# A change to a kernel

A Trainium2 kernel in Tile for eight cores. Each change is traced through the code before it is run; then its result is given, and at the end why.

## The inputs

From the reference program:

~~~python
D_MODEL = 1024
BATCH = 1
SEQ = 512
DEPTH = 1
HEAD_DIM = 64
NSA_HEADS = 8
NSA_KV_HEADS = 2
SWA_HEADS = 8
SWA_KV_HEADS = 2
N_HEADS = NSA_HEADS + SWA_HEADS
MIX_WIDTH = N_HEADS * HEAD_DIM
CMP_LEN = 32
CMP_STRIDE = 16
CMP_HIDDEN = 128
SEL_LEN = 64
N_SEL = 16
NSA_WINDOW = 512
NSA_Q_BLOCK = 64
SWA_WINDOW = 128
SWA_Q_BLOCK = 128
D_FF = 2816
CONV_W = 3
PLE_DIM = 256
RMS_EPS = 1e-6
NEG_INF = -1e30
FORCE_BONUS = 1e6
NSA_Q_W = NSA_HEADS * HEAD_DIM
NSA_KV_W = NSA_KV_HEADS * HEAD_DIM
NSA_GATE_W = 3 * NSA_HEADS
SWA_Q_W = SWA_HEADS * HEAD_DIM
SWA_KV_W = SWA_KV_HEADS * HEAD_DIM
IN_SPLITS = [NSA_Q_W] + [NSA_KV_W] * 6 + [NSA_GATE_W, SWA_Q_W, SWA_KV_W, SWA_KV_W]
IN_WIDTH = sum(IN_SPLITS)
IN_SPLIT_POINTS = [int(v) for v in np.cumsum(IN_SPLITS)[:-1]]
kernel_name = 'hybrid_nsa_swa_sink_convffn_block'
_drawn_inputs = setup_float32
def setup_float32(seed: int = 0) -> dict:
    key = jax.random.key(0)
    ks = jax.random.split(key, 24)
    f32 = jnp.float32
    L = DEPTH
    def nrm(k, shape, scale):
        return jax.random.normal(k, shape, f32) * scale
    def gain(k):
        return 1.0 + 0.02 * jax.random.normal(k, (L, D_MODEL), f32)
    return {
        'x': nrm(ks[0], (BATCH, SEQ, D_MODEL), 1.0),
        'p': nrm(ks[1], (DEPTH, BATCH, SEQ, PLE_DIM), 1.0),
        'attn_pre_g': gain(ks[2]),
        'w_in': nrm(ks[3], (L, D_MODEL, IN_WIDTH), D_MODEL ** -0.5),
        'cmp_pe_k': nrm(ks[4], (L, CMP_LEN, HEAD_DIM), 0.02),
        'cmp_w1_k': nrm(ks[5], (L, CMP_LEN * HEAD_DIM, CMP_HIDDEN), (CMP_LEN * HEAD_DIM) ** -0.5),
        'cmp_w2_k': nrm(ks[6], (L, CMP_HIDDEN, HEAD_DIM), CMP_HIDDEN ** -0.5),
        'cmp_pe_v': nrm(ks[7], (L, CMP_LEN, HEAD_DIM), 0.02),
        'cmp_w1_v': nrm(ks[8], (L, CMP_LEN * HEAD_DIM, CMP_HIDDEN), (CMP_LEN * HEAD_DIM) ** -0.5),
        'cmp_w2_v': nrm(ks[9], (L, CMP_HIDDEN, HEAD_DIM), CMP_HIDDEN ** -0.5),
        'sinks': nrm(ks[10], (L, SWA_HEADS), 1.0),
        'w_o': nrm(ks[11], (L, MIX_WIDTH, D_MODEL), MIX_WIDTH ** -0.5),
        'attn_post_g': gain(ks[12]),
        'mlp_pre_g': gain(ks[13]),
        'w_gate_up': nrm(ks[14], (L, D_MODEL, 2 * D_FF), D_MODEL ** -0.5),
        'conv_w': nrm(ks[15], (L, CONV_W, D_FF), CONV_W ** -0.5),
        'conv_b': nrm(ks[16], (L, D_FF), 0.01),
        'w_down': nrm(ks[17], (L, D_FF, D_MODEL), D_FF ** -0.5),
        'mlp_post_g': gain(ks[18]),
        'w_ple': nrm(ks[19], (L, PLE_DIM, D_MODEL), PLE_DIM ** -0.5),
        'w_ple_gate': nrm(ks[20], (L, D_MODEL, D_MODEL), D_MODEL ** -0.5),
    }
def setup_float32(seed=0):
    import zlib
    import numpy as np
    out = dict(_drawn_inputs(seed))
    spreads = {}
    factors = {'cmp_pe_k': 8.0,
     'cmp_pe_v': 6.058,
     'attn_post_g': 3.629,
     'mlp_pre_g': 3.42,
     'conv_b': 23.411,
     'mlp_post_g': 18.652}
    for name, (base, spread) in spreads.items():
        noise = np.random.default_rng([zlib.crc32(name.encode()), seed]).standard_normal(out[name].shape)
        drawn = base * np.exp(spread * noise) if base else spread * noise
        out[name] = __import__('jax').numpy.asarray(drawn.astype(out[name].dtype))
    for name, factor in factors.items():
        out[name] = (out[name] * factor).astype(out[name].dtype)
    return out
def setup_inputs():
    return {k: jnp.asarray(v).astype(jnp.bfloat16) for k, v in setup_float32(0).items()}
~~~

## The kernel

This version passes the check below. Parts that the changes do not touch are left out, as marked.

~~~python
import numpy as np
import concourse.bass as bass
from concourse import mybir
from concourse.libnrt import PhysicalAddress, get_dma_mask_from_physical, logical_to_physical_core_id
from concourse.kernels.custom_comms.subchip_allgather import plan
from concourse.kernels.custom_comms.operand import DstId, remote_transfer
BF = mybir.dt.bfloat16
F32 = mybir.dt.float32
ACT = mybir.ActivationFunctionType
ALU = mybir.AluOpType
AX = mybir.AxisListType
G8 = [list(range(8))]
EPS = 1e-6
NEG = -1e30
def input_shard_spec():
    return {}
def _slopes():
    s = np.exp2(-8.0 * (np.arange(16, dtype=np.float64) + 1.0) / 16)
    return np.stack([s[8:], s[:8]], axis=1).astype(np.float32)
def kernel(tc, ins, outs):
    nc = tc.nc
    out = outs[0]
    R = nc.partition_id()
# ... lines 24 to 29 left out
    with tc.sbuf_pool(name="const", bufs=1) as cp, \
         tc.sbuf_pool(name="work", bufs=2) as wp, \
         tc.psum_pool(name="ps", bufs=1) as pp:
        def sb(shape, dt, name, tag=None):
            return cp.tile(shape, dt, name=name, tag=tag or name)
        def mmps(name="mm"):
            return pp.tile([128, 512], F32, tag="mm", name=name, bufs=4)
        def tpps(name="tp"):
            return pp.tile([128, 1024], BF, tag="mm", name=name, bufs=4)
        def ops(name="o"):
            return pp.tile([128, 512], F32, tag="o", name=name, bufs=4)
        E = mybir.EngineType
        order = tc.manual_schedule(engines={E.PE, E.Activation, E.DVE, E.SP, E.Pool})
        order.__enter__()
        def gate(dma, ins):
            tc.add_manual_dep(dma.ins, ins.ins.name,
                              mybir.DependencyInfo(mybir.DependencyClass.Sync, mybir.DependencyReason.DATA), reason="load gate")
        epst = sb([128, 1], F32, "epst")
        nc.vector.memset(epst[:], EPS)
        dmy = sb([128, 1], F32, "dmy")
        def preload(func):
            nc.scalar.activation(dmy[:], epst[:], func)
        idb = sb([128, 128], BF, "idb")
        nc.gpsimd.memset(idb[:], 0.0)
        nc.gpsimd.affine_select(idb[:], idb[:], pattern=[[-1, 128]], base=0, channel_multiplier=1,
                                compare_op=ALU.not_equal, fill=1.0)
        idf = sb([128, 128], F32, "idf")
        nc.vector.tensor_copy(idf[:], idb[:])
        onesb = sb([128, 128], BF, "onesb")
        nc.vector.memset(onesb[:], 1.0)
        stage = sb([24, 128], BF, "stage")
        preload(ACT.Sqrt)
        xn = sb([128, 4, 1024], BF, "xn", "xnhall")
        nc.sync.dma_start(out=xn[:, 0, :], in_=x[0:128, :])
        stg0 = sb([8, 128], BF, "stg0")
        nc.scalar.dma_start(out=stg0[:], in_=ins["attn_pre_g"][0].rearrange("(c p) -> c p", p=128))
        for i, nm in enumerate(["attn_post_g", "mlp_pre_g", "mlp_post_g"]):
            nc.gpsimd.dma_start(out=stage[i * 8:(i + 1) * 8, :], in_=ins[nm][0].rearrange("(c p) -> c p", p=128))
        for i in range(1, 4):
            nc.sync.dma_start(out=xn[:, i, :], in_=x[i * 128:(i + 1) * 128, :])
        wkv = sb([128, 8, 128], BF, "wkv")
        nc.sync.dma_start(out=wkv[:, :, 0:64], in_=w_in[:, :, bass.ds(1024 + 128 * q4 - 512 * q2 + g64, 64)])
        nc.sync.dma_start(out=wkv[:, :, 64:128], in_=w_in[:, :, bass.ds(512 + 128 * q4 + 1048 * q2 + g64, 64)])
        wq = sb([128, 8, 128], BF, "wq")
        nc.sync.dma_start(out=wq[:, :, 0:64], in_=w_in[:, :, bass.ds(R * 64, 64)])
        nc.sync.dma_start(out=wq[:, :, 64:128], in_=w_in[:, :, bass.ds(1304 + R * 64, 64)])
        wgt = sb([128, 8, 3], BF, "wgt")
        nc.sync.dma_start(out=wgt[:], in_=w_in[:, :, bass.ds(1280 + R * 3, 3)])
        w1 = sb([128, 2, 32, 128], BF, "w1", "w1fall")
        w1d = [ins[nm][0].rearrange("(l d) h -> d l h", d=64) for nm in ("cmp_w1_k", "cmp_w1_v")]
        nc.sync.dma_start(out=w1[64:128, 0], in_=w1d[0])
        nc.sync.dma_start(out=w1[64:128, 1, 0:16], in_=w1d[1][:, 0:16])
        pes = sb([32, 128], BF, "pes")
        nc.gpsimd.dma_start(out=pes[:, 0:64], in_=ins["cmp_pe_k"][0])
        nc.gpsimd.dma_start(out=pes[:, 64:128], in_=ins["cmp_pe_v"][0])
        slp = sb([128, 2], F32, "slp")
        nc.gpsimd.dma_start(out=slp[:], in_=slopes_d[bass.ds(R, 1), :].to_broadcast([128, 2]))
        cst = sb([128, 1], BF, "cst")
        nc.gpsimd.dma_start(out=cst[:], in_=ins["sinks"][0:1, bass.ds(R, 1)].to_broadcast([128, 1]))
        wo = sb([128, 8, 1024], BF, "wo")
        wg = sb([128, 8, 704], BF, "wg")
        wgd = ins["w_gate_up"][0].rearrange("(c p) f -> p c f", p=128)
        wd = sb([128, 3, 1024], BF, "wd")
        wpl = sb([128, 2, 1024], BF, "wpl")
        kio = sb([128, 512], F32, "kio", "kmg")
        nc.gpsimd.iota(kio[:], pattern=[[1, 512]], base=-384, channel_multiplier=0, allow_small_or_imprecise_dtypes=True)
        pio = sb([128, 4], F32, "pio")
        nc.gpsimd.iota(pio[:], pattern=[[-128, 4]], base=0, channel_multiplier=1, allow_small_or_imprecise_dtypes=True)
        cio = sb([128, 4, 31], F32, "cio")
        nc.gpsimd.iota(cio[:], pattern=[[0, 4], [16, 31]], base=31, channel_multiplier=0, allow_small_or_imprecise_dtypes=True)
        mD = sb([128, 128], BF, "mD")
        nc.gpsimd.memset(mD[:], 0.0)
        nc.gpsimd.affine_select(mD[:], mD[:], pattern=[[1, 128]], base=0, channel_multiplier=-1, compare_op=ALU.is_ge, fill=NEG)
        mS = sb([128, 128], BF, "mS")
        nc.gpsimd.memset(mS[:], 0.0)
        nc.gpsimd.affine_select(mS[:], mS[:], pattern=[[-1, 128]], base=-1, channel_multiplier=1, compare_op=ALU.is_ge, fill=NEG)
        vld = sb([128, 4], F32, "vld")
        nc.gpsimd.memset(vld[:], 1.0)
        nc.gpsimd.affine_select(vld[:], vld[:], pattern=[[128, 4]], base=-31, channel_multiplier=1, compare_op=ALU.is_ge, fill=0.0)
        def warm(n):
            f = ops("warm")
            for _ in range(n):
                nc.tensor.matmul(f[:], lhsT=idb[:], rhs=idb[:].unsqueeze(1).to_broadcast([128, 4, 128]), start=True, stop=True)
        xt = sb([128, 8, 512], BF, "xt")
        ss = sb([128, 4], F32, "ss")
# ... lines 115 to 117 left out
        junk = wp.tile([128, 1024], BF, name="junk", bufs=1)
# ... lines 119 to 122 left out
        for i in range(4):
# ... lines 124 to 134 left out
            for c in range(nd, 8):
                nc.scalar.activation(xt[:, c, i * 128:(i + 1) * 128], tq[:, c * 128:(c + 1) * 128], ACT.Copy, scale=gn[:, c:c + 1])
        def proj(w):
            ps = mmps("prj")
            for c in range(8):
                nc.tensor.matmul(ps[:], lhsT=w[:, c, :], rhs=xt[:, c, :], start=(c == 0), stop=(c == 7))
            return ps
# ... lines 142 to 145 left out
        YP = ((0, 1), (2, 3), (4, 5), (6,), (7,))
# ... lines 147 to 149 left out
        sems = cc.sems
        kvps = ops("kvps")
        rps = ops("rps")
        for i in range(4):
            if i == 3:
                for t in range(4):
                    nc.tensor.matmul(rps[:, t * 128:(t + 1) * 128], lhsT=rr[:, t:t + 1].to_broadcast([128, 128]), rhs=idf[:], start=True, stop=True)
            for c in range(8):
                nc.tensor.matmul(kvps[:, i * 128:(i + 1) * 128], lhsT=wkv[:, c, :], rhs=xt[:, c, i * 128:(i + 1) * 128], start=(c == 0), stop=(c == 7))
        rbc = sb([128, 512], F32, "rbc")
        nc.scalar.copy(rbc[:], rps[:])
        preload(ACT.Exp)
        kv = sb([128, 512], BF, "kv")
        kvi = nc.vector.tensor_tensor(kv[:], kvps[:], rbc[:], op=ALU.mult)
        gate(nc.sync.dma_start(out=w1[64:128, 1, 16:32], in_=w1d[1][:, 16:32]), kvi)
        nc.sync.dma_start(out=wo[0:64], in_=ins["w_o"][0, 0:512].rearrange("(r d) f -> d r f", d=64))
        nc.sync.dma_start(out=wo[64:128], in_=ins["w_o"][0, 512:1024].rearrange("(r d) f -> d r f", d=64))
        sem = sems[0]
        for arm in tc.SwitchCoreId([mybir.EngineType.Pool], n=256):
            me = plan(4, arm.node_id_4 & 1)[arm.pa.phys]
            for w in me.writes[me.rank:] + me.writes[:me.rank]:
                pa = PhysicalAddress.from_phys(w.dst)
                cc.remote_dma_fused([remote_transfer(dst_ids=[DstId(rid=pa.rid, pnc=pa.pnc)], dma_engine_mask=0xffff,
                                                     remote_sem=sem.sem, src=kv[:], dst=kvg[:, me.rank, :])])
        cc.wait_inc(sem, 64, acquire=[kvg[:]])
        tN = sb([128, 512], F32, "tN", "tng")
        nc.vector.tensor_scalar(tN[:], kio[:], slp[:, 0:1], None, op0=ALU.mult)
        nc.gpsimd.affine_select(tN[:], tN[:], pattern=[[-1, 512]], base=384, channel_multiplier=1, compare_op=ALU.is_ge, fill=NEG)
        tS = sb([128, 256], F32, "tS")
        nc.vector.tensor_scalar(tS[:], kio[:, 256:512], slp[:, 1:2], None, op0=ALU.mult)
        nc.gpsimd.affine_select(tS[:], tS[:], pattern=[[-1, 256]], base=128, channel_multiplier=1, compare_op=ALU.is_ge, fill=NEG)
        nc.gpsimd.affine_select(tS[:], tS[:], pattern=[[1, 256]], base=-1, channel_multiplier=-1, compare_op=ALU.is_ge, fill=NEG)
        tC = sb([128, 4, 31], F32, "tC")
        nc.vector.tensor_scalar(tC[:], cio[:], slp[:, 0:1], None, op0=ALU.mult)
        nc.gpsimd.affine_select(tC[:], tC[:], pattern=[[128, 4], [-16, 31]], base=-31, channel_multiplier=1, compare_op=ALU.is_ge, fill=NEG)
        bN = sb([128, 4], F32, "bN")
        nc.vector.tensor_scalar(bN[:], pio[:], slp[:, 0:1], None, op0=ALU.mult)
        bS = sb([128, 2], F32, "bS")
        nc.vector.tensor_scalar(bS[:], pio[:, 0:2], slp[:, 1:2], None, op0=ALU.mult)
        w2 = sb([128, 2, 64], BF, "w2")
        nc.gpsimd.dma_start(out=w2[:, 0, :], in_=ins["cmp_w2_k"][0])
        nc.gpsimd.dma_start(out=w2[:, 1, :], in_=ins["cmp_w2_v"][0])
        xon = sb([64, 1024], BF, "xon")
        xsrc = x.rearrange("(t r a) d -> r a t d", t=4, r=8)
        pn = sb([64, 256], BF, "pn")
        psrc = ins["p"][0, 0].rearrange("(t r a) d -> r a t d", t=4, r=8)
        for t in range(4):
            nc.gpsimd.dma_start(out=xon[t::4, :], in_=xsrc[bass.ds(R, 1), :, t, :].rearrange("o a d -> (o a) d"))
            nc.gpsimd.dma_start(out=pn[t::4, :], in_=psrc[bass.ds(R, 1), :, t, :].rearrange("o a d -> (o a) d"))
        cvs = sb([4, 352], BF, "cvs")
        nc.gpsimd.dma_start(out=cvs[0:3, :], in_=ins["conv_w"][0, :, bass.ds(R * 352, 352)])
        nc.gpsimd.dma_start(out=cvs[3:4, :], in_=ins["conv_b"][0:1, bass.ds(R * 352, 352)])
        skq = sb([128, 2], F32, "skq")
        nc.vector.tensor_tensor(skq[:, 0:1], bS[:, 0:1], cst[:], op=ALU.add)
        nc.vector.tensor_scalar(skq[:, 1:2], skq[:, 0:1], -1.0, None, op0=ALU.mult)
        qT = sb([128, 512], BF, "qT")
        ps = proj(wq)
        nc.vector.scalar_tensor_tensor(qT[:], ps[:], 0.125, rbc[:], op0=ALU.mult, op1=ALU.mult)
        pep = tpps("pep")
        nc.tensor.transpose(pep[64:128, 0:32], pes[:, 0:64], idb[0:32, 0:32])
        nc.tensor.transpose(pep[64:128, 32:64], pes[:, 64:128], idb[0:32, 0:32])
        pe = sb([128, 2, 32], BF, "pe")
        nc.vector.tensor_copy(pe[64:128].rearrange("p j l -> p (j l)"), pep[64:128, 0:64])
        gtp = ops("gtp")
        for i in range(4):
            for c in range(8):
# ... lines 216 to 222 left out
        nmf = sb([128, 4, 4], F32, "nmf")
        nmb = sb([128, 4, 4], BF, "nmb")
        jb = wp.tile([128, 512], BF, name="jb", bufs=1)
# ... lines 226 to 232 left out
            nc.gpsimd.memset(a[:, 0:8], 0.0)
            ab.append(a)
        QK = {1: (qT[0:64], kvg[0:64, 2]), 2: (qT[0:64], kvg[0:64, 0]), 3: (qT[64:128], kvg[64:128, 2])}
        def pass1(ty, tiles=range(4)):
            q, k = QK[ty]
            mm0 = None
            for i in tiles:
                j0 = 0 if ty < 3 else max(i - 1, 0)
                n = (i + 1 - j0) * 128
                s = mmps("s")
                mm = nc.tensor.matmul(s[:, 0:n], lhsT=q[:, i * 128:(i + 1) * 128], rhs=k[:, j0 * 128:j0 * 128 + n], start=True, stop=True)
                mm0 = mm0 or mm
                tab = tN[:, 512 - n:512] if ty < 3 else tS[:, 256 - n:256]
                nc.vector.tensor_tensor_reduce(jb[:, 0:n], s[:, 0:n], tab, scale=-1.0, scalar=3e38 if ty < 3 else skq[:, 1:2],
                                               op0=ALU.add, op1=ALU.min, accum_out=nmf[:, ty, i:i + 1])
            if tiles[-1] == 3:
                nc.vector.tensor_copy(nmb[:, ty, :], nmf[:, ty, :])
            return mm0
        PT = {}
        def pass2(ty, ds=None):
            q, k = QK[ty]
            for d in ds or range(4 if ty < 3 else 2):
                st = mmps("st")
                nb = 4 - d
                n = nb * 128
                for j in range(nb):
                    nc.tensor.matmul(st[:, j * 128:(j + 1) * 128], lhsT=k[:, j * 128:(j + 1) * 128],
                                     rhs=q[:, (j + d) * 128:(j + d + 1) * 128], start=(j == 0), stop=False)
                msk = mD if d == 0 else (mS if ty == 3 else None)
                for j in range(nb):
                    nc.tensor.matmul(st[:, j * 128:(j + 1) * 128], lhsT=nmb[:, ty, j + d:j + d + 1].to_broadcast([128, 128]),
                                     rhs=idb[:], start=False, stop=(msk is None and j == nb - 1))
                if msk is not None:
                    for j in range(nb):
                        nc.tensor.matmul(st[:, j * 128:(j + 1) * 128], lhsT=idb[:], rhs=msk[:], start=False, stop=(j == nb - 1))
                pt = sb([128, 512], BF, f"pt{ty}{d}")
                nc.scalar.activation(pt[:, 0:n], st[:, 0:n], ACT.Exp, bias=(bN if ty < 3 else bS)[:, d:d + 1])
                PT[ty, d] = pt
        hp = ops("hp")
        hbias = sb([128, 2], F32, "hbias")
        def comp_bias(j):
            for l in range(32):
                nc.tensor.matmul(hp[:, 62 + j:63 + j], lhsT=w1[64:128, j, l, :], rhs=pe[64:128, j, l:l + 1], start=(l == 0), stop=(l == 31))
        def comp_hid(j):
            src = kvg[64:128, j].rearrange("p (n l) -> p n l", l=16)
            for l in range(32):
                rhs = src[:, 0:31, l] if l < 16 else src[:, 1:32, l - 16]
                nc.tensor.matmul(hp[:, j * 31:(j + 1) * 31], lhsT=w1[64:128, j, l, :], rhs=rhs, start=(l == 0), stop=(l == 31))
        def pv(ty, o, i):
            sl, vi = {1: (1, 0), 2: (2, 1), 3: (3, 2)}[ty]
            dd = range(i + 1) if ty < 3 else range(2 if i else 1)
            for d in dd:
                nc.tensor.matmul(o[:, i * 65:(i + 1) * 65], lhsT=PT[ty, d][:, (i - d) * 128:(i - d + 1) * 128],
                                 rhs=vn[:, i - d, vi, :], start=(d == 0), stop=(d == dd[-1]))
        def v4(o):
            return o[:, 0:260].rearrange("p (t e) -> p t e", t=4)
        onat = sb([128, 4, 128], BF, "onat")
        W = sb([128, 3, 4], F32, "W")
        acc = sb([128, 4, 64], F32, "acc")
        acc2 = sb([128, 4, 64], F32, "acc2")
        def weigh(ty, o, dst):
            nc.vector.reciprocal(W[:, ty, :], v4(o)[:, :, 64])
            nc.vector.tensor_tensor(W[:, ty, :], W[:, ty, :], gt[:, :, ty], op=ALU.mult)
            nc.vector.tensor_tensor(dst[:], v4(o)[:, :, 0:64], W[:, ty, :].unsqueeze(2).to_broadcast([128, 4, 64]), op=ALU.mult)
        comp_bias(0)
        warm(2)
        pass1(1)
        vtp = pp.tile([128, 1024], BF, tag="o", name="vtp", bufs=4)
        for i in range(4):
            nc.tensor.transpose(vtp[:, i * 128:(i + 1) * 128], kvg[:, 3, i * 128:(i + 1) * 128], idb[:])
        for i in range(4):
            nc.tensor.transpose(vtp[:, 512 + i * 64:512 + (i + 1) * 64], kvg[0:64, 1, i * 128:(i + 1) * 128], idb[0:64, 0:64])
        nc.scalar.copy(vn[:, :, 0::2, 0:64], vtp[:, 0:512].rearrange("p (t j d) -> p t j d", t=4, j=2))
        nc.scalar.copy(vn[:, :, 1, 0:64], vtp[:, 512:768].rearrange("p (t d) -> p t d", t=4))
        comp_hid(0)
        warm(2)
        pass1(3)
        warm(1)
        comp_bias(1)
        comp_hid(1)
        hid = sb([128, 2, 31], F32, "hid")
        h2_ = sb([128, 62], F32, "h2_")
        hb = sb([128, 62], BF, "hb")
        hidf = hid[:].rearrange("p j n -> p (j n)")
        pass2(1, (0, 1))
        pass1(2, (0,))
        nc.vector.tensor_copy(hbias[:], hp[:, 62:64])
        nc.vector.tensor_tensor(hid[:], hp[:, 0:62].rearrange("p (j n) -> p j n", j=2), hbias[:].unsqueeze(2).to_broadcast([128, 2, 31]), op=ALU.add)
        pass1(2, (1,))
        nc.vector.tensor_tensor(h2_[:], hidf, hidf, op=ALU.mult)
        pass2(1, (2, 3))
        pass1(2, (2,))
        nc.vector.tensor_scalar(h2_[:], h2_[:], 0.044715, 1.0, op0=ALU.mult, op1=ALU.add)
        nc.vector.tensor_tensor(h2_[:], h2_[:], hidf, op=ALU.mult)
        pass1(2, (3,))
        nc.scalar.activation(h2_[:], h2_[:], ACT.Tanh, scale=0.7978845608028654)
        nc.vector.scalar_tensor_tensor(hb[:], h2_[:], 1.0, hidf, op0=ALU.add, op1=ALU.mult)
        pass2(3)
        cps = ops("cps")
        nc.tensor.matmul(cps[0:64, 0:31], lhsT=w2[:, 0, :], rhs=hb[:, 0:31], start=True, stop=True)
        nc.tensor.matmul(cps[0:31, 64:128], lhsT=hb[:, 31:62], rhs=w2[:, 1, :], start=True, stop=True)
        kcT = sb([64, 31], BF, "kcT")
        nc.vector.tensor_scalar(kcT[:], cps[0:64, 0:31], 0.5, None, op0=ALU.mult)
        nc.vector.tensor_scalar(vc[:, 0:64], cps[0:31, 64:128], 0.5, None, op0=ALU.mult)
        pass2(2, (0, 1))
        cs = ops("cs")
        for i in range(4):
            nc.tensor.matmul(cs[:, i * 31:(i + 1) * 31], lhsT=qT[0:64, i * 128:(i + 1) * 128], rhs=kcT[:], start=True, stop=True)
        csf = sb([128, 4, 31], F32, "csf")
        nc.vector.tensor_tensor(csf[:], cs[:, 0:124].rearrange("p (t n) -> p t n", t=4), tC[:], op=ALU.add)
        nc.vector.tensor_reduce(nmf[:, 0, :], csf[:], axis=AX.X, op=ALU.max)
        nc.vector.tensor_tensor(csf[:], csf[:], nmf[:, 0, :].unsqueeze(2).to_broadcast([128, 4, 31]), op=ALU.subtract)
        cpb = sb([128, 4, 31], BF, "cpb")
        nc.scalar.activation(cpb[:], csf[:], ACT.Exp)
        esk = sb([128, 4], F32, "esk")
        nc.scalar.activation(esk[:], nmb[:, 3, :], ACT.Exp, bias=skq[:, 0:1])
        oS = ops("oS")
        for i in range(4):
            pv(1, oS, i)
        weigh(1, oS, acc)
        pass2(2, (2, 3))
        oX = ops("oX")
        for i in range(4):
            pv(3, oX, i)
        ctp = tpps("ctp")
        for i in range(4):
            nc.tensor.transpose(ctp[0:31, i * 128:(i + 1) * 128], cpb[:, i, :], idb[:])
        cpt = sb([31, 512], BF, "cpt")
        nc.scalar.copy(cpt[:], ctp[0:31, 0:512])
        nc.vector.tensor_tensor(esk[:], esk[:], v4(oX)[:, :, 64], op=ALU.add)
        nc.vector.reciprocal(esk[:], esk[:])
        nc.vector.tensor_tensor(onat[:, :, 64:128], v4(oX)[:, :, 0:64], esk[:].unsqueeze(2).to_broadcast([128, 4, 64]), op=ALU.mult)
        misc = tpps("misc")
        nc.tensor.transpose(misc[:, 0:24], stage[:], idb[0:24, 0:24])
        for k in range(3):
            n = 128 if k < 2 else 96
            nc.tensor.transpose(misc[0:n, 32 + 4 * k:36 + 4 * k], cvs[:, k * 128:k * 128 + n], idb[0:4, 0:4])
        for c in range(2):
            nc.tensor.transpose(misc[:, 64 + c * 64:128 + c * 64], pn[:, c * 128:(c + 1) * 128], idb[0:64, 0:64])
        for c in range(8):
            nc.tensor.transpose(misc[:, 256 + c * 64:320 + c * 64], xon[:, c * 128:(c + 1) * 128], idb[0:64, 0:64])
        oC = ops("oC")
        for i in range(4):
            nc.tensor.matmul(oC[:, i * 65:(i + 1) * 65], lhsT=cpt[:, i * 128:(i + 1) * 128], rhs=vc[:], start=True, stop=True)
        weigh(0, oC, acc2)
        nc.gpsimd.tensor_tensor(acc[:], acc[:], acc2[:], op=ALU.add)
        oW = ops("oW")
        for i in range(4):
            pv(2, oW, i)
        acc3 = sb([128, 4, 64], F32, "acc3")
        weigh(2, oW, acc3)
        nc.vector.tensor_tensor(onat[:, :, 0:64], acc3[:], acc[:], op=ALU.add)
        wf = mmps("wf")
        for _ in range(7):
            nc.tensor.matmul(wf[:], lhsT=idb[:], rhs=idb[:].unsqueeze(1).to_broadcast([128, 4, 128]), start=True, stop=True)
        cv = sb([128, 3, 4], F32, "cv")
        nc.scalar.copy(gn[:, 8:32], misc[:, 0:24])
        nc.scalar.copy(cv[:, 0:2].rearrange("p k j -> p (k j)"), misc[:, 32:40])
        nc.scalar.copy(cv[0:96, 2], misc[0:96, 40:44])
        pT = sb([128, 2, 64], BF, "pT")
        nc.scalar.copy(pT[:].rearrange("p c t -> p (c t)"), misc[:, 64:192])
        xo = sb([128, 512], BF, "xo")
        nc.scalar.copy(xo[:], misc[:, 256:768])
        sem = sems[1]
        inc = cc.remote_dma_broadcast_einops(og[:], onat[:], remote_sem=sem, rearrange="R (S a) t c -> S (a t) R c")
        cc.wait_inc(sem, inc, acquire=[og[:]])
        preload(ACT.Sqrt)
        def bc(r, n=8):
            return r[:].unsqueeze(1).to_broadcast([128, n, 64])
        def v3(t):
            return t.rearrange("p (c t) -> p c t", t=64)
        def gb(lo, n=8):
            return gn[:, lo:lo + n].unsqueeze(2).to_broadcast([128, n, 64])
        GG = sb([128, 8], F32, "GG")
        nc.gpsimd.tensor_tensor(GG[:], gn[:, 8:16], gn[:, 16:24], op=ALU.mult)
# ... lines 408 to 418 left out
        HS = (slice(0, 256), slice(256, 512))
        def tokmm(ps, w, rhs, nk):
            for c in range(8):
                for k in range(nk):
                    nc.tensor.matmul(ps[:, c * 64:(c + 1) * 64], lhsT=w[:, k, c * 128:(c + 1) * 128], rhs=rhs[:, k, :],
                                     start=(k == 0), stop=(k == nk - 1))
        def inv_rms(srcs, name, mid=None):
            sq = wp.tile([128, 512], BF, name="sq")
# ... lines 427 to 444 left out
        mgg = sb([128, 512], F32, "mgg", "kmg")
        def mk_mgg():
            for h in range(2):
                nc.vector.tensor_tensor(v3(mgg[:, HS[h]]), v3(mx[h][:, 0:256]), GG[:, 4 * h:4 * h + 4].unsqueeze(2).to_broadcast([128, 4, 64]), op=ALU.mult)
# ... lines 449 to 467 left out
        hv = [t[:].rearrange("p r (c t) -> p r c t", c=4) for t in hall]
        def gu(ps, col, m, cs):
            for c in cs:
                t = nc.tensor.matmul(ps[0:m, :], lhsT=wg[:, c, col:col + m], rhs=hv[c // 4][:, :, c % 4, :], start=(c == 0), stop=(c == 7))
            return t
        NF = (128, 128, 96)
        gk = []
        ges = []
        for k in range(3):
# ... lines 477 to 491 left out
            y = wp.tile([128, 512], F32, name="y")
# ... lines 493 to 495 left out
            ge = wp.tile([128, 512], F32, name="ge", bufs=3)
# ... lines 497 to 508 left out
        yb = sb([128, 8, 512], BF, "yb", "xnhall")
        def down(c, k):
            n = 128 if k < 2 else 96
            nc.tensor.matmul(ych[c][:], lhsT=wd[0:n, k, c * 128:(c + 1) * 128], rhs=aas[k][0:n, :], start=(k == 0), stop=(k == 2))
# ... lines 513 to 515 left out
        for c in range(8):
# ... lines 517 to 526 left out
            else:
                nc.scalar.copy(yb[:, c, :], ych[c][:])
            for p, cs_ in enumerate(YP):
                if cs_[-1] == c:
                    inc = cc.remote_dma_broadcast_einops(ytmp[p][:], yb[:, cs_[0]:c + 1, :], remote_sem=sems[5 + p], rearrange="R p c (S q) -> S p R c q")
        for p in range(5):
            cc.wait_inc(sems[5 + p], inc, acquire=[ytmp[p][:]])
        block.__exit__(None, None, None)
        preload(ACT.Sqrt)
        ep = ops("ep")
        tokmm(ep, wpl, pT, 2)
        eh = sb([128, 512], F32, "eh")
        nc.scalar.mul(eh[:], ep[:], 0.5)
        yp = [mmps(f"yp{h}") for h in range(2)]
        for p, cs_ in enumerate(YP):
            o = (cs_[0] % 4) * 64
            for r in range(8):
                nc.tensor.matmul(yp[cs_[0] // 4][:, o:o + 64 * len(cs_)], lhsT=idb[:], rhs=ytmp[p][:, r].rearrange("p c t -> p (c t)"),
                                 start=(cs_[0] % 4 == 0 and r == 0), stop=(cs_[-1] % 4 == 3 and r == 7))
        yg = sb([128, 512], F32, "yg")
        def mk_yg():
            for h in range(2):
                nc.vector.tensor_tensor(v3(yg[:, HS[h]]), v3(yp[h][:, 0:256]), gb(24 + 4 * h, 4), op=ALU.mult)
# ... lines 550 to 558 left out
        gp = [mmps(f"gp{h}") for h in range(2)]
        def gpm(h, k0):
            for k in range(k0, k0 + 4):
                for c in range(4):
                    nc.tensor.matmul(gp[h][:, c * 64:(c + 1) * 64], lhsT=wpg[:, k, (4 * h + c) * 128:(4 * h + c + 1) * 128],
                                     rhs=x2b[:, k * 64:(k + 1) * 64], start=(k == 0 and c == 0), stop=(k == 7 and c == 3))
# ... lines 565 to 571 left out
        od = out[0].rearrange("(t r a) (h f) -> h a t r f", t=4, r=8, h=2)
        with tc.collective(replica_groups=G8, shared_outs=[yb[:]], sems=2) as cc:
# ... lines 574 to 576 left out
            for h in range(2):
                s = HS[h]
                P = slice(h * 64, h * 64 + 64)
# ... lines 580 to 585 left out
                for arm in tc.SwitchCoreId([mybir.EngineType.Pool], n=256):
# ... lines 587 to 590 left out
                    cc.remote_dma_fused([remote_transfer(dst_ids=[DstId(rid=pa.rid, pnc=pa.pnc)], dma_engine_mask=mask,
                                                         remote_sem=sems[h].sem, src=fo[P, :], dst=yb[P, r, :])])
                    if h == 1 and r == 0:
                        for g in range(2):
                            cc.wait_inc(sems[g], 4 * 16 + 4 * 8, acquire=[yb[g * 64:g * 64 + 64]])
        for h in range(2):
            for t in range(4):
                (nc.sync if t % 2 else nc.scalar).dma_start(out=od[h, :, t], in_=yb[h * 64 + t:h * 64 + 64:4])
        order.__exit__(None, None, None)
~~~

## The check

Each version is built for the chip and then run in the instruction-level simulator with its race detector on. The run must end, and the outputs must be finite and agree with the reference within bounds. A version can fail by a data race, a semaphore race, a deadlock, NaN or inf, wrong values, a read of memory that it has not written, or a refusal by the build. The simulator fills memory that was never written with NaN and refuses most reads of bytes that still belong to an earlier tile. Tile gives a tile its slot at its first write; tiles of one tag take their slots in the order in which the code first writes them, while other ready work may be reordered; a deadlock over slots is found when the kernel is built.

## Change 1, to the kernel above

~~~diff
--- before.py
+++ after.py
@@ -57,6 +57,8 @@
         nc.vector.tensor_copy(idf[:], idb[:])
         onesb = sb([128, 128], BF, "onesb")
         nc.vector.memset(onesb[:], 1.0)
+        sel = sb([128, 16], BF, "sel")
+        nc.gpsimd.tensor_copy(sel[:], idb[:, bass.ds(R * 16, 16)])
         stage = sb([24, 128], BF, "stage")
         preload(ACT.Sqrt)
         xn = sb([128, 4, 1024], BF, "xn", "xnhall")
@@ -78,7 +80,6 @@
         w1 = sb([128, 2, 32, 128], BF, "w1", "w1fall")
         w1d = [ins[nm][0].rearrange("(l d) h -> d l h", d=64) for nm in ("cmp_w1_k", "cmp_w1_v")]
         nc.sync.dma_start(out=w1[64:128, 0], in_=w1d[0])
-        nc.sync.dma_start(out=w1[64:128, 1, 0:16], in_=w1d[1][:, 0:16])
         pes = sb([32, 128], BF, "pes")
         nc.gpsimd.dma_start(out=pes[:, 0:64], in_=ins["cmp_pe_k"][0])
         nc.gpsimd.dma_start(out=pes[:, 64:128], in_=ins["cmp_pe_v"][0])
@@ -86,6 +87,7 @@
         nc.gpsimd.dma_start(out=slp[:], in_=slopes_d[bass.ds(R, 1), :].to_broadcast([128, 2]))
         cst = sb([128, 1], BF, "cst")
         nc.gpsimd.dma_start(out=cst[:], in_=ins["sinks"][0:1, bass.ds(R, 1)].to_broadcast([128, 1]))
+        pn = sb([128, 4, 256], BF, "pn")
         wo = sb([128, 8, 1024], BF, "wo")
         wg = sb([128, 8, 704], BF, "wg")
         wgd = ins["w_gate_up"][0].rearrange("(c p) f -> p c f", p=128)
@@ -97,12 +99,6 @@
         nc.gpsimd.iota(pio[:], pattern=[[-128, 4]], base=0, channel_multiplier=1, allow_small_or_imprecise_dtypes=True)
         cio = sb([128, 4, 31], F32, "cio")
         nc.gpsimd.iota(cio[:], pattern=[[0, 4], [16, 31]], base=31, channel_multiplier=0, allow_small_or_imprecise_dtypes=True)
-        mD = sb([128, 128], BF, "mD")
-        nc.gpsimd.memset(mD[:], 0.0)
-        nc.gpsimd.affine_select(mD[:], mD[:], pattern=[[1, 128]], base=0, channel_multiplier=-1, compare_op=ALU.is_ge, fill=NEG)
-        mS = sb([128, 128], BF, "mS")
-        nc.gpsimd.memset(mS[:], 0.0)
-        nc.gpsimd.affine_select(mS[:], mS[:], pattern=[[-1, 128]], base=-1, channel_multiplier=1, compare_op=ALU.is_ge, fill=NEG)
         vld = sb([128, 4], F32, "vld")
         nc.gpsimd.memset(vld[:], 1.0)
         nc.gpsimd.affine_select(vld[:], vld[:], pattern=[[128, 4]], base=-31, channel_multiplier=1, compare_op=ALU.is_ge, fill=0.0)
@@ -151,7 +147,7 @@
         kvps = ops("kvps")
         rps = ops("rps")
         for i in range(4):
-            if i == 3:
+            if i == 2:
                 for t in range(4):
                     nc.tensor.matmul(rps[:, t * 128:(t + 1) * 128], lhsT=rr[:, t:t + 1].to_broadcast([128, 128]), rhs=idf[:], start=True, stop=True)
             for c in range(8):
@@ -160,10 +156,7 @@
         nc.scalar.copy(rbc[:], rps[:])
         preload(ACT.Exp)
         kv = sb([128, 512], BF, "kv")
-        kvi = nc.vector.tensor_tensor(kv[:], kvps[:], rbc[:], op=ALU.mult)
-        gate(nc.sync.dma_start(out=w1[64:128, 1, 16:32], in_=w1d[1][:, 16:32]), kvi)
-        nc.sync.dma_start(out=wo[0:64], in_=ins["w_o"][0, 0:512].rearrange("(r d) f -> d r f", d=64))
-        nc.sync.dma_start(out=wo[64:128], in_=ins["w_o"][0, 512:1024].rearrange("(r d) f -> d r f", d=64))
+        nc.vector.tensor_tensor(kv[:], kvps[:], rbc[:], op=ALU.mult)
         sem = sems[0]
         for arm in tc.SwitchCoreId([mybir.EngineType.Pool], n=256):
             me = plan(4, arm.node_id_4 & 1)[arm.pa.phys]
@@ -189,19 +182,16 @@
         w2 = sb([128, 2, 64], BF, "w2")
         nc.gpsimd.dma_start(out=w2[:, 0, :], in_=ins["cmp_w2_k"][0])
         nc.gpsimd.dma_start(out=w2[:, 1, :], in_=ins["cmp_w2_v"][0])
-        xon = sb([64, 1024], BF, "xon")
-        xsrc = x.rearrange("(t r a) d -> r a t d", t=4, r=8)
-        pn = sb([64, 256], BF, "pn")
-        psrc = ins["p"][0, 0].rearrange("(t r a) d -> r a t d", t=4, r=8)
-        for t in range(4):
-            nc.gpsimd.dma_start(out=xon[t::4, :], in_=xsrc[bass.ds(R, 1), :, t, :].rearrange("o a d -> (o a) d"))
-            nc.gpsimd.dma_start(out=pn[t::4, :], in_=psrc[bass.ds(R, 1), :, t, :].rearrange("o a d -> (o a) d"))
         cvs = sb([4, 352], BF, "cvs")
         nc.gpsimd.dma_start(out=cvs[0:3, :], in_=ins["conv_w"][0, :, bass.ds(R * 352, 352)])
         nc.gpsimd.dma_start(out=cvs[3:4, :], in_=ins["conv_b"][0:1, bass.ds(R * 352, 352)])
         skq = sb([128, 2], F32, "skq")
         nc.vector.tensor_tensor(skq[:, 0:1], bS[:, 0:1], cst[:], op=ALU.add)
-        nc.vector.tensor_scalar(skq[:, 1:2], skq[:, 0:1], -1.0, None, op0=ALU.mult)
+        g_ = nc.vector.tensor_scalar(skq[:, 1:2], skq[:, 0:1], -1.0, None, op0=ALU.mult)
+        gate(nc.sync.dma_start(out=w1[64:128, 1], in_=w1d[1]), g_)
+        nc.sync.dma_start(out=wo[0:64], in_=ins["w_o"][0, 0:512].rearrange("(r d) f -> d r f", d=64))
+        nc.sync.dma_start(out=wo[64:128], in_=ins["w_o"][0, 512:1024].rearrange("(r d) f -> d r f", d=64))
+        nc.sync.dma_start(out=pn[:], in_=ins["p"][0, 0].rearrange("(t p) d -> p t d", t=4))
         qT = sb([128, 512], BF, "qT")
         ps = proj(wq)
         nc.vector.scalar_tensor_tensor(qT[:], ps[:], 0.125, rbc[:], op0=ALU.mult, op1=ALU.mult)
@@ -233,40 +223,50 @@
             nc.gpsimd.memset(a[:, 0:8], 0.0)
             ab.append(a)
         QK = {1: (qT[0:64], kvg[0:64, 2]), 2: (qT[0:64], kvg[0:64, 0]), 3: (qT[64:128], kvg[64:128, 2])}
-        def pass1(ty, tiles=range(4)):
+        def s_mm(ty, tiles, bank):
             q, k = QK[ty]
-            mm0 = None
+            off, res = 0, {}
             for i in tiles:
                 j0 = 0 if ty < 3 else max(i - 1, 0)
                 n = (i + 1 - j0) * 128
-                s = mmps("s")
-                mm = nc.tensor.matmul(s[:, 0:n], lhsT=q[:, i * 128:(i + 1) * 128], rhs=k[:, j0 * 128:j0 * 128 + n], start=True, stop=True)
-                mm0 = mm0 or mm
-                tab = tN[:, 512 - n:512] if ty < 3 else tS[:, 256 - n:256]
-                nc.vector.tensor_tensor_reduce(jb[:, 0:n], s[:, 0:n], tab, scale=-1.0, scalar=3e38 if ty < 3 else skq[:, 1:2],
-                                               op0=ALU.add, op1=ALU.min, accum_out=nmf[:, ty, i:i + 1])
-            if tiles[-1] == 3:
+                nc.tensor.matmul(bank[:, off:off + n], lhsT=q[:, i * 128:(i + 1) * 128], rhs=k[:, j0 * 128:j0 * 128 + n], start=True, stop=True)
+                res[i] = (bank, off, n)
+                off += n
+            return res
+        def s_max(ty, i, where):
+            bank, off, n = where
+            tab = tN[:, 512 - n:512] if ty < 3 else tS[:, 256 - n:256]
+            nc.vector.tensor_tensor_reduce(jb[:, 0:n], bank[:, off:off + n], tab, scale=-1.0, scalar=3e38 if ty < 3 else skq[:, 1:2],
+                                           op0=ALU.add, op1=ALU.min, accum_out=nmf[:, ty, i:i + 1])
+            if i == 3:
                 nc.vector.tensor_copy(nmb[:, ty, :], nmf[:, ty, :])
-            return mm0
         PT = {}
-        def pass2(ty, ds=None):
+        def pass2(ty, ds):
             q, k = QK[ty]
-            for d in ds or range(4 if ty < 3 else 2):
-                st = mmps("st")
-                nb = 4 - d
-                n = nb * 128
-                for j in range(nb):
-                    nc.tensor.matmul(st[:, j * 128:(j + 1) * 128], lhsT=k[:, j * 128:(j + 1) * 128],
-                                     rhs=q[:, (j + d) * 128:(j + d + 1) * 128], start=(j == 0), stop=False)
-                msk = mD if d == 0 else (mS if ty == 3 else None)
-                for j in range(nb):
-                    nc.tensor.matmul(st[:, j * 128:(j + 1) * 128], lhsT=nmb[:, ty, j + d:j + d + 1].to_broadcast([128, 128]),
-                                     rhs=idb[:], start=False, stop=(msk is None and j == nb - 1))
-                if msk is not None:
-                    for j in range(nb):
-                        nc.tensor.matmul(st[:, j * 128:(j + 1) * 128], lhsT=idb[:], rhs=msk[:], start=False, stop=(j == nb - 1))
+            st = mmps("st")
+            off, pos = 0, {}
+            for d in ds:
+                pos[d] = off
+                off += 4 - d
+            for d in ds:
+                for j in range(4 - d):
+                    c = (pos[d] + j) * 128
+                    nc.tensor.matmul(st[:, c:c + 128], lhsT=k[:, j * 128:(j + 1) * 128], rhs=q[:, (j + d) * 128:(j + d + 1) * 128],
+                                     start=(c == 0), stop=False)
+            for d in ds:
+                for j in range(4 - d):
+                    c = (pos[d] + j) * 128
+                    nc.tensor.matmul(st[:, c:c + 128], lhsT=nmb[:, ty, j + d:j + d + 1].to_broadcast([128, 128]), rhs=idb[:],
+                                     start=False, stop=(c == (off - 1) * 128))
+            for d in ds:
+                n = (4 - d) * 128
                 pt = sb([128, 512], BF, f"pt{ty}{d}")
-                nc.scalar.activation(pt[:, 0:n], st[:, 0:n], ACT.Exp, bias=(bN if ty < 3 else bS)[:, d:d + 1])
+                nc.scalar.activation(pt[:, 0:n], st[:, pos[d] * 128:pos[d] * 128 + n], ACT.Exp, bias=(bN if ty < 3 else bS)[:, d:d + 1])
+                p3 = pt[:, 0:n].rearrange("p (j q) -> p j q", q=128)
+                if d == 0:
+                    nc.gpsimd.affine_select(p3, p3, pattern=[[0, 4], [1, 128]], base=0, channel_multiplier=-1, compare_op=ALU.is_ge, fill=0.0)
+                elif ty == 3:
+                    nc.gpsimd.affine_select(p3, p3, pattern=[[0, 3], [-1, 128]], base=-1, channel_multiplier=1, compare_op=ALU.is_ge, fill=0.0)
                 PT[ty, d] = pt
         hp = ops("hp")
         hbias = sb([128, 2], F32, "hbias")
@@ -294,9 +294,17 @@
             nc.vector.reciprocal(W[:, ty, :], v4(o)[:, :, 64])
             nc.vector.tensor_tensor(W[:, ty, :], W[:, ty, :], gt[:, :, ty], op=ALU.mult)
             nc.vector.tensor_tensor(dst[:], v4(o)[:, :, 0:64], W[:, ty, :].unsqueeze(2).to_broadcast([128, 4, 64]), op=ALU.mult)
+        warm(3)
         comp_bias(0)
-        warm(2)
-        pass1(1)
+        bA, bB, bC = mmps("s"), mmps("s"), mmps("s")
+        xA, xB = ops("sx"), ops("sx")
+        S1 = s_mm(1, (0, 2), bA)
+        S3 = s_mm(3, (0, 1), xA)
+        S1.update(s_mm(1, (1,), bB))
+        S3.update(s_mm(3, (2, 3), xB))
+        S1.update(s_mm(1, (3,), bC))
+        for i in range(4):
+            s_max(1, i, S1[i])
         vtp = pp.tile([128, 1024], BF, tag="o", name="vtp", bufs=4)
         for i in range(4):
             nc.tensor.transpose(vtp[:, i * 128:(i + 1) * 128], kvg[:, 3, i * 128:(i + 1) * 128], idb[:])
@@ -304,37 +312,44 @@
             nc.tensor.transpose(vtp[:, 512 + i * 64:512 + (i + 1) * 64], kvg[0:64, 1, i * 128:(i + 1) * 128], idb[0:64, 0:64])
         nc.scalar.copy(vn[:, :, 0::2, 0:64], vtp[:, 0:512].rearrange("p (t j d) -> p t j d", t=4, j=2))
         nc.scalar.copy(vn[:, :, 1, 0:64], vtp[:, 512:768].rearrange("p (t d) -> p t d", t=4))
+        for i in range(4):
+            s_max(3, i, S3[i])
         comp_hid(0)
-        warm(2)
-        pass1(3)
-        warm(1)
+        wf = mmps("wf")
+        for _ in range(4):
+            nc.tensor.matmul(wf[:], lhsT=idb[:], rhs=idb[:].unsqueeze(1).to_broadcast([128, 4, 128]), start=True, stop=True)
+        pass2(1, (0,))
+        S2 = s_mm(2, (0, 2), mmps("s"))
+        pass2(1, (1,))
+        S2.update(s_mm(2, (1,), mmps("s")))
+        S2.update(s_mm(2, (3,), mmps("s")))
+        pass2(1, (2, 3))
+        pass2(3, (0,))
+        pass2(3, (1,))
         comp_bias(1)
         comp_hid(1)
         hid = sb([128, 2, 31], F32, "hid")
         h2_ = sb([128, 62], F32, "h2_")
         hb = sb([128, 62], BF, "hb")
         hidf = hid[:].rearrange("p j n -> p (j n)")
-        pass2(1, (0, 1))
-        pass1(2, (0,))
+        for i in range(4):
+            s_max(2, i, S2[i])
         nc.vector.tensor_copy(hbias[:], hp[:, 62:64])
         nc.vector.tensor_tensor(hid[:], hp[:, 0:62].rearrange("p (j n) -> p j n", j=2), hbias[:].unsqueeze(2).to_broadcast([128, 2, 31]), op=ALU.add)
-        pass1(2, (1,))
         nc.vector.tensor_tensor(h2_[:], hidf, hidf, op=ALU.mult)
-        pass2(1, (2, 3))
-        pass1(2, (2,))
         nc.vector.tensor_scalar(h2_[:], h2_[:], 0.044715, 1.0, op0=ALU.mult, op1=ALU.add)
         nc.vector.tensor_tensor(h2_[:], h2_[:], hidf, op=ALU.mult)
-        pass1(2, (3,))
         nc.scalar.activation(h2_[:], h2_[:], ACT.Tanh, scale=0.7978845608028654)
         nc.vector.scalar_tensor_tensor(hb[:], h2_[:], 1.0, hidf, op0=ALU.add, op1=ALU.mult)
-        pass2(3)
+        pass2(2, (0,))
+        pass2(2, (1,))
+        pass2(2, (2, 3))
         cps = ops("cps")
         nc.tensor.matmul(cps[0:64, 0:31], lhsT=w2[:, 0, :], rhs=hb[:, 0:31], start=True, stop=True)
         nc.tensor.matmul(cps[0:31, 64:128], lhsT=hb[:, 31:62], rhs=w2[:, 1, :], start=True, stop=True)
         kcT = sb([64, 31], BF, "kcT")
         nc.vector.tensor_scalar(kcT[:], cps[0:64, 0:31], 0.5, None, op0=ALU.mult)
         nc.vector.tensor_scalar(vc[:, 0:64], cps[0:31, 64:128], 0.5, None, op0=ALU.mult)
-        pass2(2, (0, 1))
         cs = ops("cs")
         for i in range(4):
             nc.tensor.matmul(cs[:, i * 31:(i + 1) * 31], lhsT=qT[0:64, i * 128:(i + 1) * 128], rhs=kcT[:], start=True, stop=True)
@@ -350,7 +365,6 @@
         for i in range(4):
             pv(1, oS, i)
         weigh(1, oS, acc)
-        pass2(2, (2, 3))
         oX = ops("oX")
         for i in range(4):
             pv(3, oX, i)
@@ -367,10 +381,6 @@
         for k in range(3):
             n = 128 if k < 2 else 96
             nc.tensor.transpose(misc[0:n, 32 + 4 * k:36 + 4 * k], cvs[:, k * 128:k * 128 + n], idb[0:4, 0:4])
-        for c in range(2):
-            nc.tensor.transpose(misc[:, 64 + c * 64:128 + c * 64], pn[:, c * 128:(c + 1) * 128], idb[0:64, 0:64])
-        for c in range(8):
-            nc.tensor.transpose(misc[:, 256 + c * 64:320 + c * 64], xon[:, c * 128:(c + 1) * 128], idb[0:64, 0:64])
         oC = ops("oC")
         for i in range(4):
             nc.tensor.matmul(oC[:, i * 65:(i + 1) * 65], lhsT=cpt[:, i * 128:(i + 1) * 128], rhs=vc[:], start=True, stop=True)
@@ -383,16 +393,26 @@
         weigh(2, oW, acc3)
         nc.vector.tensor_tensor(onat[:, :, 0:64], acc3[:], acc[:], op=ALU.add)
         wf = mmps("wf")
-        for _ in range(7):
+        for _ in range(4):
             nc.tensor.matmul(wf[:], lhsT=idb[:], rhs=idb[:].unsqueeze(1).to_broadcast([128, 4, 128]), start=True, stop=True)
+        own = mmps("own")
+        ow = own[:].rearrange("p (c a t) -> p c a t", c=8, t=4)
+        for c in range(8):
+            for t in range(4):
+                nc.tensor.matmul(ow[:, c, :, t], lhsT=xn[:, t, c * 128:(c + 1) * 128], rhs=sel[:], start=True, stop=True)
+        ownp = mmps("ownp")
+        ow = ownp[:, 0:128].rearrange("p (c a t) -> p c a t", c=2, t=4)
+        for c in range(2):
+            for t in range(4):
+                nc.tensor.matmul(ow[:, c, :, t], lhsT=pn[:, t, c * 128:(c + 1) * 128], rhs=sel[:], start=True, stop=True)
         cv = sb([128, 3, 4], F32, "cv")
         nc.scalar.copy(gn[:, 8:32], misc[:, 0:24])
         nc.scalar.copy(cv[:, 0:2].rearrange("p k j -> p (k j)"), misc[:, 32:40])
         nc.scalar.copy(cv[0:96, 2], misc[0:96, 40:44])
         pT = sb([128, 2, 64], BF, "pT")
-        nc.scalar.copy(pT[:].rearrange("p c t -> p (c t)"), misc[:, 64:192])
+        nc.scalar.copy(pT[:].rearrange("p c t -> p (c t)"), ownp[:, 0:128])
         xo = sb([128, 512], BF, "xo")
-        nc.scalar.copy(xo[:], misc[:, 256:768])
+        nc.scalar.copy(xo[:], own[:])
         sem = sems[1]
         inc = cc.remote_dma_broadcast_einops(og[:], onat[:], remote_sem=sem, rearrange="R (S a) t c -> S (a t) R c")
         cc.wait_inc(sem, inc, acquire=[og[:]])
@@ -536,7 +556,7 @@
         ep = ops("ep")
         tokmm(ep, wpl, pT, 2)
         eh = sb([128, 512], F32, "eh")
-        nc.scalar.mul(eh[:], ep[:], 0.5)
+        nc.vector.tensor_scalar(eh[:], ep[:], 0.5, None, op0=ALU.mult)
         yp = [mmps(f"yp{h}") for h in range(2)]
         for p, cs_ in enumerate(YP):
             o = (cs_[0] % 4) * 64
@@ -593,6 +613,7 @@
                     if h == 1 and r == 0:
                         for g in range(2):
                             cc.wait_inc(sems[g], 4 * 16 + 4 * 8, acquire=[yb[g * 64:g * 64 + 64]])
+        od = out[0].rearrange("(t r a) (h f) -> h a t r f", t=4, r=8, h=2)
         for h in range(2):
             for t in range(4):
                 (nc.sync if t % 2 else nc.scalar).dma_start(out=od[h, :, t], in_=yb[h * 64 + t:h * 64 + 64:4])
~~~

### Trace

1. The hunks, in order:
   - `sel` [128,16] BF: a Pool copy of 16 columns of `idb` at `R * 16`.
   - The early half load of `w1[64:128, 1]` goes.
   - `pn` becomes [128,4,256].
   - `mD` and `mS` go.
   - The `rps` matmuls move from `i == 3` to `i == 2`.
   - The w1 and wo loads move behind a gate on `skq`, joined by a whole-`p` load; `xon` and its DMAs go.
   - `pass1` splits into `s_mm` and `s_max`; `pass2` packs several d per bank and masks after the exponential, on Pool.
   - The attention schedule is rewritten over tags "mm" and "o" (4 slots each).
   - The transposes of `pn` and `xon` become selection matmuls into `own` and `ownp`.
   - `eh` moves to VectorE; `od` is defined twice.

2. `sel`. `idb` is complete on Pool before the copy, and both operands are SBUF. Column a of `sel` is one at partition 16R+a. The offset reaches at most 112+16 = 128, inside `idb`.

3. Loads. Could the new gate close a cycle? `g_` needs `skq[:, 0:1]`, which needs `bS` and `cst`; these come from `pio`, `slp` and a Pool DMA issued before the exchange. Nothing among them reads `w1`, `wo` or `pn`. `comp_bias(0)` reads `w1[64:128, 0]`, still loaded early, and `comp_bias(1)` reads half 1, whole under the new load. Every partition and t of `pn` is written by `"(t p) d -> p t d"`. In space, `pn` grows by 1536 bytes and `sel` adds 32, while `xon` (2048) and the masks (512) leave, so the total falls.

4. `rps` at `i == 2`. It has its own bank, and `rr` comes from the earlier phase (its lines are left out). The kvps columns of a finished i keep their data when a later `start` clears only bits, as the Trainium skill's PSUM page states.

5. `s_mm` widths. Type 1: tiles 0 and 2 take 128+384 = 512 columns in `bA`, tile 1 takes 256 in `bB`, tile 3 takes 512 in `bC`. Type 3: 128+256 = 384 in `xA`, 256+256 = 512 in `xB`. Every matmul is a complete group, so a second `start=True` in the bank loses no sum. `s_max` reads the same offsets, and `nmb` is copied at i = 3, after all four minima.

6. Slots of "o". After `warm(3)`, `hp`, `xA`, `xB` and `vtp` make four. The `vtp` copies and `s_max(3, ...)` come before any further "o" tile; `cps` follows the reads of `hp`. From `cs` to `oW` each tile has its readers written before a fifth is wanted. The reads of `gtp` are partly left out, but no printed later line reads it.

7. Slots of "mm". `bA`, `bB`, `bC` are read by `s_max(1, i, ...)` before `wf` and the first `st`. Then three S2 banks stay live while the `st` tiles of `pass2(1, (2, 3))`, `pass2(3, (0,))` and `pass2(3, (1,))` pass through the fourth slot, each read by an `activation` in between. `s_max(2, ...)` needs no further slot. At the end `misc`, `wf`, `own` and `ownp` are four, `ctp` having been read by `cpt`. No cycle.

8. `pass2` accumulation. For (0,): c = 0, 128, 256, 384, with `start` at c = 0 only. For (2,3): pos = {2: 0, 3: 2}, off = 3, columns 0, 128, 256, with `stop` at 256. Later first writes find cleared bits and overwrite; the `nmb` matmuls add. Every region is written twice and read afterwards. Sums are right.

9. Mask shapes. At d = 0, p3 is [128,4,128] with pattern `[[0, 4], [1, 128]]`, keeping q ≥ k. For type 3 at d = 1, p3 is [128,3,128], keeping k > q. These match the removed masks. Pool touches only SBUF here, and `pv` reads `PT` after Pool's write, ordered by Tile.

10. Before, −1e30 was added to the score before Exp; now Exp sees future keys unmasked. How large can the argument be? It is s(q,k) + slope·(k − 128d) − m(q), with m the masked maximum, floored for type 3 by the sink plus slope·q. For types 1 and 2, `_slopes` gives at most 2^-4.5 = 0.044, so the bias reaches 127·0.044 = 5.6: harmless.

11. Type 3 uses column 1, `s[:8]`. On core R = 0 the slope is 2^-0.5 = 0.7071. At d = 0, q = 0 and k = 127, `bS` contributes 127·0.7071 = 89.80. fp32, and bf16 with the same exponent range, end at about exp(88.72). The argument passes that when s − m > −1.08. At distance 126 the bias is 89.10, needing s − m > −0.38; at 125 it is 88.39, needing s − m > 0.33.

12. Are those scores reached? Normalised x with `w_in` scaled by D_MODEL^-0.5 and the factor 0.125 gives s a spread near 1. At q = 0, m is the largest of the sink, s(0,0) and the previous block's keys lowered by 0.7, 1.4 and so on: about 1. Distance 127 alone crosses the line nearly half the time per tile; four tiles and the pairs at 126, 125 and 124 make at least one crossing close to certain on core 0. On core 1 the slope is 0.5, reaching 63.5: finite. So `pt30` receives +inf from `nc.scalar.activation(pt[:, 0:n], ...)`.

13. Does the later line remove it? Every crossing has k > q, and the `affine_select` with `fill=0.0` replaces those elements before `pv`. As a select, it leaves the final outputs finite and right. But the inf is first stored in `pt`, then read by Pool. Whether the simulator stops there is not in the printed lines; the option of an inf "on the way" suggests that it does.

14. `own`. Row t·128+16R+a of x sits at `xn[16R+a, t]`, and the output column is c·64+4a+t, the order of the old `xon[t::4]`. `ownp` does likewise over 128 columns, matching `pT`. One-hot sums are exact. `xn` is now read late, and its tag "xnhall" also serves `yb`, which is first written after these reads. Whether `hall` shares the tag is left out; two separate whole tiles could not be live together in its one slot, so sharing is unlikely. Whether lines 124 to 134 keep `xn` raw is left out too.

15. Tail. `ep` is one PSUM input to VectorE, written to SBUF: legal. The second `od` repeats the first.

16. Weighing: slots, sums, masks and indices close. What remains is the overflow of Exp on core 0 in the sliding-window diagonal, nearly certain from the input distribution, erased only after it is stored. The forecast is a non-finite value on the way, with a pass if only the outputs are examined.

Verdict before the run: it produces NaN or inf (chance of passing: 38 in 100).

### Result

The version produced NaN or inf.

~~~text
concourse.bass_interp.WorkerFailure: Worker process crashed during simulation: 1 (exit code 1)
Worker 1 raised bass_rust.NonfiniteError: dt.float32@st_1568_set:[[512, 128], [1, 512]]_acted has 11 nonfinite elements, 0.01678466796875%
~~~

## Trying a fix

Steps 10 to 13 found it. The `st` view of 512 columns is a d = 0 bank; 11 of its 65536 Exp results are nonfinite. The message equates Worker 1 with no R. A repair must mask type 3, d = 0 before Exp; Pool cannot reach PSUM, so TensorE adds `mD`.

~~~diff
--- before.py
+++ after.py
@@ -100,4 +100,7 @@
         cio = sb([128, 4, 31], F32, "cio")
         nc.gpsimd.iota(cio[:], pattern=[[0, 4], [16, 31]], base=31, channel_multiplier=0, allow_small_or_imprecise_dtypes=True)
+        mD = sb([128, 128], BF, "mD")
+        nc.gpsimd.memset(mD[:], 0.0)
+        nc.gpsimd.affine_select(mD[:], mD[:], pattern=[[1, 128]], base=0, channel_multiplier=-1, compare_op=ALU.is_ge, fill=NEG)
         vld = sb([128, 4], F32, "vld")
         nc.gpsimd.memset(vld[:], 1.0)
@@ -254,4 +257,8 @@
                     nc.tensor.matmul(st[:, c:c + 128], lhsT=k[:, j * 128:(j + 1) * 128], rhs=q[:, (j + d) * 128:(j + d + 1) * 128],
                                      start=(c == 0), stop=False)
+            if ty == 3 and 0 in ds:
+                for j in range(4):
+                    c = (pos[0] + j) * 128
+                    nc.tensor.matmul(st[:, c:c + 128], lhsT=idb[:], rhs=mD[:], start=False, stop=False)
             for d in ds:
                 for j in range(4 - d):
~~~

Every future key of type 3 at d = 0 now enters Exp near -1e30 and gives zero; at d = 1 the bias is never positive, and types 1 and 2 add at most 5.6. `mD` costs 256 bytes, fewer than the change freed. The late read of `xn` under the tag "xnhall" may hide a race with left-out lines, which is the main remaining risk. Chance of passing: 77 in 100.

The patched version passed the check.

The run confirms that masking type 3 at d = 0 before Exp cures the overflow (not run on a chip). "A repair must mask" is too strong: a VectorE minimum of `st` with, say, 80 less each partition's bias would also bound the argument and leave the allowed keys alone (not run). That bank gives up part of the late masking, and its Pool `affine_select` now changes nothing and could go. The remaining late masks stay. The race over "xnhall" was a guess at left-out lines; the check reported none.

## Why change 1 failed

The result sets the rule: a nonfinite activation result stops the run, even where a later instruction would replace it. Before the change, `mD` and `mS` were added into `st` by an `idb` matmul ahead of Exp, so a masked score gave 0 whatever its bias. The row maximum in `nmb` gave no such protection, since it covers allowed keys only.

On a chip only the checker objects: every overflowing element has k > q, and `affine_select` with `fill=0.0` replaces it before `pv` reads `pt` (not run).

The trace in hindsight. The forecast was right, and steps 10 to 13 decided it. The biases at distances 127, 126 and 125 hold when recounted. Step 13 leans on an option of an inf "on the way", words that the check does not contain; the check says only "NaN or inf".

Step 13 rested on a guess that the simulator stops at the inf; the message settles that it does, at the float32 result of the activation. Step 12's estimate of score spread was also a guess; the small count of nonfinite elements agrees with it. The doubts over `hall` sharing "xnhall", raw `xn`, and the omitted `gtp` reads rested on left-out lines. The patched version leaves those lines as they are and passed, so the check found no fault in any of them.

To carry over. When a mask moves from before an exponential to after it, bound the exponent of the masked entries, positional bias at the steepest slope included, because the row maximum does not cover them and the simulator stops at a nonfinite activation result.
